# A change to a kernel

A Trainium2 kernel in raw Bass. Each change is traced through the code before it is run; then its result is given, and at the end why.

## The inputs

From the reference program:

~~~python
D_MODEL = 1024
BATCH = 1
SEQ = 1024
DEPTH = 1
D_PLE = 256
D_MIX = D_MODEL
ATTN_HEADS = 8
HEAD_DIM = 64
D_ATTN = ATTN_HEADS * HEAD_DIM
POOL_WINDOWS = (2, 4, 8, 16)
POOL_GROUPS = len(POOL_WINDOWS)
D_POOL = D_MIX - D_ATTN
POOL_CH = D_POOL // POOL_GROUPS
D_IN = 3 * D_ATTN + ATTN_HEADS + D_POOL
D_FF = int(math.ceil(8 * D_MODEL / 3 / 256) * 256)
Q_BLOCK = 128
RMS_EPS = 1e-6
DEPTH_2 = 2
CHUNK = 64
MEM_LEN = 256
MEM_HEADS = 4
MEM_W = MEM_HEADS * HEAD_DIM
MIX_W = D_MODEL
BR_W = MIX_W - MEM_W
A_HEADS = BR_W // HEAD_DIM
B_HEADS = BR_W // (2 * HEAD_DIM)
LORA_W = 64
LORA_A = 64
N_A = DEPTH_2 // 2
N_B = DEPTH_2 - N_A
A_SHIFT = 3 * BR_W + LORA_W + LORA_A
A_IN = A_SHIFT + BR_W + 2 * MEM_W
B_IN = 2 * BR_W + 2 * MEM_W
NORM_EPS = 1e-6
LNX_EPS = 64e-5
_drawn_inputs = setup_inputs
def setup_inputs(seed=0):
    out = dict(first_inputs(seed))
    for name, value in second_inputs(seed + 1).items():
        if name != "x":
            out[name + "_2"] = value
    return out
def setup_inputs(seed=0):
    import zlib
    import numpy as np
    out = dict(_drawn_inputs(seed))
    spreads = {}
    factors = {'mem_norm_2': 8.0,
     'a_w2_2': 8.398,
     'a_lnx_b_2': 13.529,
     'b_lam_k1_2': 4.654,
     'b_subln_2': 15.966,
     'a_a0_2': 6.11,
     'a_k_k_2': 6.032,
     'a_k_a_2': 4.831,
     'a_lnx_w_2': 4.992,
     'kv_norm_2': 3.589}
    for name, (base, spread) in spreads.items():
        noise = np.random.default_rng([zlib.crc32(name.encode()), seed]).standard_normal(out[name].shape)
        drawn = base * np.exp(spread * noise) if base else spread * noise
        out[name] = __import__('jax').numpy.asarray(drawn.astype(out[name].dtype))
    for name, factor in factors.items():
        out[name] = (out[name] * factor).astype(out[name].dtype)
    return out
~~~

## The kernel

This version passes the check below. Parts that the changes do not touch are left out, as marked.

~~~python
import itertools
import math
from contextlib import ExitStack
import numpy as np
import concourse.bass as bass
import concourse.mybir as mybir
F32 = mybir.dt.float32
F32R = mybir.dt.float32r
F16 = mybir.dt.float16
I32 = mybir.dt.int32
ALU = mybir.AluOpType
ACT = mybir.ActivationFunctionType
AX = mybir.AxisListType
P = 128
D = 1024
S = 1024
KT = D // P
ST = S // P
HALF = 512
# ... lines 20 to 28 left out
FT = FF // P
PLE = 256
MEM = 256
# ... lines 32 to 48 left out
    def __init__(self, sem, table, first):
        self.sem, self.table, self.first, self.n = sem, table, first, 0
    def up(self, event, by=1):
        self.n += by
        assert not self.first or event not in self.table, event
        self.table[event] = self.n
        return self.sem, by
    def at(self, event):
        if self.first:
            return self.sem, self.table.get(event, 1)
        return self.sem, self.table[event]
# ... lines 60 to 69 left out
    def __init__(self, shared, name):
        self.shared, self.name = shared, name
    def up(self, event, by=1):
        return self.shared.up((self.name, event), by)
    def at(self, event):
        return self.shared.at((self.name, event))
class Signals:
    def __init__(self, nc, ctx, known):
        self.nc, self.ctx, self.known, self.by_name = nc, ctx, known, {}
        self.first = "built" not in known
# ... lines 80 to 92 left out
class Kernel:
    X, XH, XL, RING = 0, 8192, 16384, 24576
    SLOTS, SLOT = 4, 2048
    CONST = RING + SLOTS * SLOT
    F = CONST + 2432
    COLS = 53200
    R = F + 15360
    def __init__(self, nc, ctx, A, out, known):
# ... lines 101 to 105 left out
        self.ps = ctx.enter_context(nc.psum_tensor("ps", [P, 8, HALF], F32))
        self.x = self.at(self.X, KT, S)
        self.scratch = {n: nc.dram_tensor(n, shape, F32).ap() for n, shape in (
            ("negc", [ATT_H, S]), ("xs", [P, KT, S]), ("gates", [P, KT, S]), ("memkv", [2, P, 1024]))}
        self.n_ids, self.n_banks, self.product_banks = 0, 0, 4
        self.free = {}
        self.act_set = None
        self.col = self.CONST
        self.ident, self.ones, self.block64 = self.const(P), self.const(P), self.const(P)
        self.n_vec = sum(n for _, n in VEC_ROWS)
        self.vecs = self.const(self.n_vec)
        self.vec, at = {}, 0
# ... lines 118 to 121 left out
        self.rtok, self.carry = self.const(ST, 4), self.const(32)
        self.low = self.const(CH)
        self.up_col = self.col
        self.up, self.upi, self.eye = self.const(CH), self.const(CH), self.const(CH)
# ... lines 126 to 169 left out
    def bank_free(self, pe, b, n=1):
# ... lines 171 to 178 left out
    def __init__(self, k):
        self.k, self.s, self.id = k, k.s, k.new_id()
    def plan(self):
        pass
    def sp(self, sp):
        pass
    def pe(self, pe):
        pass
    def act(self, act):
        pass
    def dve(self, dve):
        pass
# ... lines 191 to 194 left out
    def __init__(self, k, one=False):
        super().__init__(k)
        self.one = one
class Ring(Step):
    def __init__(self, k, slots):
        super().__init__(k)
        self.slots = slots
# ... lines 202 to 234 left out
    def __init__(self, k, **events):
        super().__init__(k)
        self.events = events
    def wait(self, engine, name):
        for signal, event in self.events.get(name, ()):
            engine.wait_ge(*self.s[signal].at(event))
    def sp(self, sp):
        self.wait(sp, "sp")
    def pe(self, pe):
        self.wait(pe, "pe")
    def act(self, act):
        self.wait(act, "act")
    def dve(self, dve):
        self.wait(dve, "dve")
    def pool(self, pool):
        self.wait(pool, "pool")
class Squares:
    def __init__(self, k, col, n):
        self.bufs, self.n = [k.at(col + j * HALF, HALF) for j in range(n)], 0
        self.had = [None] * n
    def turn(self, event):
# ... lines 256 to 260 left out
    def __init__(self, k):
        super().__init__(k)
        self.rows = k.at(k.R, 2, P)
# ... lines 264 to 269 left out
        at = 0
# ... lines 271 to 290 left out
    def act(self, act):
        act.wait_ge(*self.s.made.at("ones"))
class Vectors(Step):
    def __init__(self, k, begin):
        super().__init__(k)
        self.rows = begin.rows
    def pe(self, pe):
        k, s, ps = self.k, self.s, self.k.ps
# ... lines 299 to 302 left out
        k.free[3] = ("step_dve", "vecs")
    def dve(self, dve):
        k, s, ps = self.k, self.s, self.k.ps
        dve.wait_ge(*s.turn.at("vecs"))
        dve.tensor_copy(k.vecs, ps[:, 3, 0:k.n_vec]).then_inc(*s.step_dve.up("vecs"))
# ... lines 308 to 312 left out
        at = k.R
# ... lines 314 to 374 left out
    def __init__(self, hi, lo, ready):
        self.hi, self.lo, self.ready, self.waited = hi, lo, ready, set()
# ... lines 377 to 382 left out
    def __init__(self, k, i, row, dma, junk, hi, lo, col, n_cols=D):
        super().__init__(k)
        self.i, self.row, self.dma, self.junk, self.hi, self.lo = i, row, dma, junk, hi, lo
        self.n = n_cols // P
        self.ss, self.r = col[:, 0:1], col[:, 1:2]
        self.bank = 4 + 2 * (i % 2)
# ... lines 389 to 391 left out
        act.activation(self.junk, self.row, ACT.Square, accum_out=self.ss).then_inc(*s.row_sq.up(self.id))
# ... lines 393 to 397 left out
    def dve(self, dve):
        k, s = self.k, self.s
        dve.wait_ge(*s.row_r.at(self.id))
        dve.tensor_scalar(self.row, self.row, self.r, None, ALU.mult).then_inc(*s.row_scaled.up(self.id))
class TurnRow(Step):
    def __init__(self, k, row):
        super().__init__(k)
        self.row = row
    def pe(self, pe):
        k, s, row = self.k, self.s, self.row
# ... lines 408 to 413 left out
        k.free[row.bank] = k.free[row.bank + 1] = ("lo_of_x_dve", row.id)
class SplitRow(Step):
    def __init__(self, k, row):
        super().__init__(k)
        self.row = row
    def turned(self):
        return self.k.banks(self.row.bank).rearrange("p (a b) -> p a b", a=self.row.n)
    def act(self, act):
        s, row = self.s, self.row
        act.wait_ge(*s.turn.at(row.id))
        act.copy(row.hi, self.turned()).then_inc(*s.hi_of_x.up(row.id))
    def dve(self, dve):
        s, row = self.s, self.row
        dve.wait_ge(*s.hi_of_x.at(row.id))
        dve.tensor_tensor(row.lo, self.turned(), row.hi.bitcast(F32), ALU.subtract).then_inc(*s.lo_of_x_dve.up(row.id))
class Rsqrt(Step):
    def __init__(self, k, acc, out, bank, width, summed):
        super().__init__(k)
        self.acc, self.out, self.bank, self.width, self.summed = acc, out, bank, width, summed
        self.n = acc.shape[1]
# ... lines 434 to 438 left out
        k.free[self.bank] = ("step_act", (self.id, "ln"))
# ... lines 440 to 447 left out
    def __init__(self, k, tiles, acc, waits=()):
        super().__init__(k)
        self.tiles, self.acc, self.waits = tiles, acc, waits
        self.turns, self.squares = {}, k.sq_x
        self.summed = self.id, len(tiles) - 1
# ... lines 453 to 457 left out
        for name, event in self.waits:
# ... lines 459 to 472 left out
    def __init__(self, k, src, nk, n, gain=None):
        self.k, self.s, self.src, self.nk, self.n, self.gain = k, k.s, src, nk, n, gain
        self.id = k.new_id()
# ... lines 476 to 478 left out
        k, at = self.k, self.k.RING + slot * self.k.SLOT
        self.slot, self.before = slot, before
# ... lines 481 to 487 left out
    def __init__(self, k, w):
        super().__init__(k)
        self.w = w
# ... lines 491 to 496 left out
    def __init__(self, k, w):
        super().__init__(k)
        self.w = w
# ... lines 500 to 505 left out
    def __init__(self, k, w):
        super().__init__(k)
        self.w = w
# ... lines 509 to 515 left out
    def dve(self, dve):
        s, w = self.s, self.w
        dve.wait_ge(*s.w_hi.at(w.id))
        dve.tensor_tensor(w.lo, w.raw, w.hi.bitcast(F32), ALU.subtract).then_inc(*s.w_lo.up(w.id))
class Product(Step):
    def __init__(self, k, w, x, evict, i, h=0, n=HALF, col=0):
# ... lines 522 to 525 left out
        self.bank = k.next_bank()
        self.out = k.ps[:, self.bank, 0:n]
        w.last = self.id
# ... lines 529 to 531 left out
        self.bank = bank
# ... lines 533 to 550 left out
        k.free[self.bank] = self.evict.freed(self)
    def act(self, act):
        self.evict.act(act, self)
    def dve(self, dve):
        self.evict.dve(dve, self)
    def pool(self, pool):
        self.evict.pool(pool, self)
    def sp(self, sp):
        self.evict.sp(sp, self)
# ... lines 560 to 563 left out
        self.bank = k.next_bank()
# ... lines 565 to 568 left out
        self.bank = bank
# ... lines 570 to 590 left out
        k.free[self.bank] = self.evict.freed(self)
    def act(self, act):
        self.evict.act(act, self)
    def dve(self, dve):
        self.evict.dve(dve, self)
class Part(Step):
    def __init__(self, k, of, units, act_later=False):
        super().__init__(k)
        self.of, self.at, self.weights, self.act_later = of, units, of.weights, act_later
        self.first, self.last = units[0] == 0, units[-1] == of.units() - 1
# ... lines 601 to 604 left out
    def pe(self, pe):
        self.of.pe(pe, self.at)
    def dve(self, dve):
        if self.last:
            self.of.dve(dve)
    def act(self, act):
        if self.last and not self.act_later:
            self.of.act(act)
class Evict:
    def __init__(self, k, dst, scale=1.0):
        self.k, self.s, self.dst, self.scale = k, k.s, dst, scale
# ... lines 616 to 619 left out
    def act(self, act, st):
        if st.h == 0:
            act.wait_ge(*self.s.linear.at(st.id))
            act.activation(self.dst(st.i)[:, st.span], st.out, ACT.Copy, scale=self.scale).then_inc(*self.s.copied_act.up(st.id))
    def dve(self, dve, st):
        if st.h:
            dve.wait_ge(*self.s.linear.at(st.id))
            dve.tensor_scalar(self.dst(st.i)[:, st.span], st.out, self.scale, None, ALU.mult).then_inc(*self.s.copied_dve.up(st.id))
    def pool(self, pool, st):
        pass
    def sp(self, sp, st):
        pass
class EvictNormed(Evict):
    def __init__(self, k, dst, r, rstd_ids, scale=None):
        super().__init__(k, dst, scale)
        self.r, self.rstd_ids = r, rstd_ids
    def freed(self, st):
        return "copied_dve", st.id
    def act(self, act, st):
        pass
# ... lines 640 to 648 left out
    def __init__(self, k, dst, r=None, rtok_ids=None):
        super().__init__(k, dst)
        self.r, self.rtok_ids = r, rtok_ids
    def freed(self, st):
        return ("tokens_dve" if st.j % 2 else "tokens_act"), st.id
    def act(self, act, st):
        if st.j % 2 == 0:
            act.wait_ge(*self.s.linear.at(st.id))
            act.activation(self.dst(st.j), st.out, ACT.Copy, scale=self.r(st.j) if self.r else 1.0).then_inc(*self.s.tokens_act.up(st.id))
# ... lines 658 to 663 left out
class EvictSquares(Evict):
    def __init__(self, k, dst, acc, gain):
        super().__init__(k, dst)
        self.acc, self.gain = acc, gain
        self.id, self.turns, self.n, self.squares = k.new_id(), {}, [0, 0], k.sq_out
    def summed(self, h, n=KT):
        return self.id, h, n - 1
# ... lines 671 to 693 left out
    def __init__(self, k, dst, bias):
        super().__init__(k, dst)
        self.bias = bias
    def freed(self, st):
        return "copied_dve", st.id
    def act(self, act, st):
        pass
    def sp(self, sp, st):
        if st.h == 0:
            b = self.k.A["b_forget"].rearrange("l h -> (l h)").rearrange("(h o) -> h o", o=1)
            sp.dma_start(self.bias, b).then_inc(*self.s.dma_bias.up("b_forget", 16))
# ... lines 705 to 710 left out
class EvictShift(Evict):
    def __init__(self, k, dst, zt, dz, mu, r, rstd_ids):
        super().__init__(k, dst)
        self.zt, self.dz, self.mu, self.r, self.rstd_ids = zt, dz, mu, r, rstd_ids
        self.seq = []
# ... lines 716 to 719 left out
    def act(self, act, st):
        pass
    def dve(self, dve, st):
# ... lines 723 to 740 left out
        dve.scalar_tensor_tensor(self.dst(j)[:, st.span], dz, self.mu[:, j:j + 1], zt[:, 1:HALF + 1],
                                 ALU.mult, ALU.add).then_inc(*s.shifted.up(st.id))
class EvictStore(Evict):
    def __init__(self, k, bufs, r, rstd_ids, row, count):
        super().__init__(k, None)
        self.bufs, self.r, self.rstd_ids, self.row = bufs, r, rstd_ids, row
        self.seq = count
# ... lines 748 to 753 left out
    def dve(self, dve, st):
# ... lines 755 to 757 left out
        dve.wait_ge(*s.rstd.at(self.rstd_ids[st.h]))
# ... lines 759 to 765 left out
    def sp(self, sp, st):
        s, n = self.s, self.seq.index(st.id)
        sp.wait_ge(*s.stage_silu.at(st.id))
        sp.dma_start(self.k.scratch["gates"][:, self.row + st.i, st.span], self.buf(st)).then_inc(*s[f"dma_stage{n % 2}"].up(st.id, 16))
class EvictGate(EvictStore):
    def __init__(self, k, bufs, gated, r, rstd_ids, row, count):
        super().__init__(k, bufs, r, rstd_ids, row, count)
        self.gated = gated
    def dve(self, dve, st):
# ... lines 775 to 777 left out
        dve.wait_ge(*s.rstd.at(self.rstd_ids[st.h]))
# ... lines 779 to 787 left out
    def pool(self, pool, st):
# ... lines 789 to 792 left out
        pool.tensor_tensor(self.buf(st), self.buf(st), self.gated, ALU.add).then_inc(*s.stage_gated.up(st.id))
    def sp(self, sp, st):
        s, n = self.s, self.seq.index(st.id)
        sp.wait_ge(*s.stage_gated.at(st.id))
        sp.dma_start(self.k.scratch["gates"][:, self.row + st.i, st.span], self.buf(st)).then_inc(*s[f"dma_stage{n % 2}"].up(st.id, 16))
class Gated(Step):
    def __init__(self, k, of):
        super().__init__(k)
        self.of = of
    def act(self, act):
        self.of.act(act)
    def pool(self, pool):
        self.of.pool(pool)
    def sp(self, sp):
        self.of.sp(sp)
class EvictEmbedding(Evict):
    def __init__(self, k, e, e_events, bufs):
        super().__init__(k, None)
        self.e, self.e_events, self.bufs = e, e_events, bufs
        self.seq = []
# ... lines 813 to 825 left out
    def dve(self, dve, st):
        s, k, b = self.s, self.k, self.buf(st)
        name, event = self.e_events(st.i, st.h)
# ... lines 829 to 832 left out
        dve.tensor_tensor(k.x[:, st.i, st.span], k.x[:, st.i, st.span], b, ALU.add).then_inc(*s.gated.up(st.id))
class Residual(Step):
    def __init__(self, k, key, j, h, y=None, r=None, rstd_id=None, x_op=None, acc=None, x_events=None, waits=None, alone=False):
        super().__init__(k)
        self.key, self.j, self.h, self.y, self.r, self.rstd_id, self.x_op, self.acc = key or self.id, j, h, y, r, rstd_id, x_op, acc
        self.x_events, self.waits = x_events or (lambda q: ("x_added_dve" if alone else "x_added", (self.key, q))), waits or (lambda q: ())
# ... lines 839 to 845 left out
    def pool(self, pool):
        k, s, j, q = self.k, self.s, self.j, self.j - 2
        if self.y is not None and j < KT and not self.alone:
            pool.wait_ge(*s.y_scaled.at((self.key, j)))
            pool.tensor_tensor(k.x[:, j, self.span], k.x[:, j, self.span], self.y[:, j, self.span], ALU.add).then_inc(*s.x_added.up((self.key, j)))
# ... lines 851 to 854 left out
    def act(self, act):
# ... lines 856 to 858 left out
        for name, event in self.waits(j):
            act.wait_ge(*s[name].at(event))
        name, event = self.x_events(j)
        act.wait_ge(*s[name].at(event))
        act.copy(self.x_op.hi[j][:, self.span], k.x[:, j, self.span]).then_inc(*s.hi_of_x.up((self.key, j)))
# ... lines 864 to 868 left out
    def dve(self, dve):
        k, s, j, q = self.k, self.s, self.j, self.j - 2
        if self.y is not None and j < KT:
            y = self.y[:, j, self.span]
            if j == 0:
                dve.wait_ge(*s.rstd.at(self.rstd_id))
            dve.tensor_tensor(y, y, self.r, ALU.mult).then_inc(*s.y_scaled.up((self.key, j)))
        if self.x_op and q >= 0:
# ... lines 877 to 880 left out
            if self.acc is not None and q:
# ... lines 882 to 884 left out
                dve.tensor_tensor(self.acc, self.acc, self.turns[q][0], ALU.add).then_inc(*s.sq_added.up((self.key, q)))
        if self.y is not None and j < KT and self.alone:
            dve.wait_ge(*s.y_scaled.at((self.key, j)))
            dve.tensor_tensor(k.x[:, j, self.span], k.x[:, j, self.span], self.y[:, j, self.span], ALU.add).then_inc(*s.x_added_dve.up((self.key, j)))
def residual(k, h, **how):
# ... lines 890 to 897 left out
    def __init__(self, k, z, a, one, copied):
        super().__init__(k)
        self.z, self.a, self.one, self.copied = z, a, one, copied
# ... lines 901 to 923 left out
class Pooling(Step):
    def __init__(self, k, u, sums, inv, pw, mix, copied):
        super().__init__(k)
        self.u, self.sums, self.inv, self.pw, self.mix, self.copied = u, sums, inv, pw, mix, copied
    def sp(self, sp):
        w = self.k.A["w_pool"].rearrange("l g a b -> (l g a) b").rearrange("(g a) b -> a g b", a=P)
        sp.dma_start(self.pw, w).then_inc(*self.s.dma_pool.up("w_pool", 16))
# ... lines 931 to 939 left out
        for name, event in self.copied:
# ... lines 941 to 947 left out
    def group_dve(self, dve, g):
# ... lines 949 to 953 left out
        while step < win:
            to = bufs[0]
            bufs.reverse()
            dve.tensor_tensor(to[:, LEAD:], cur[:, LEAD:], cur[:, LEAD - step:LEAD + S - step],
                              ALU.add).then_inc(*s.step_dve.up(("sum", g, step)))
# ... lines 959 to 973 left out
    def __init__(self, k, of, g):
        super().__init__(k)
        self.of, self.g = of, g
    def dve(self, dve):
        dve.wait_ge(*self.s.step_dve.at("sums"))
        self.of.group_dve(dve, self.g)
class PoolProduct(Step):
    def __init__(self, k, of, g):
        super().__init__(k)
        self.of, self.g, self.bank = of, g, 4 + 2 * (g % 2)
# ... lines 984 to 993 left out
        k.free[self.bank] = k.free[self.bank + 1] = ("pool_scaled", g)
# ... lines 995 to 999 left out
class Scaled(Step):
    def __init__(self, k, tiles, r, rstd_id):
        super().__init__(k)
        self.tiles, self.r, self.rstd_id = tiles, r, rstd_id
    def dve(self, dve):
        s = self.s
        dve.wait_ge(*s.rstd.at(self.rstd_id))
# ... lines 1007 to 1009 left out
class MixSplit(Step):
    def __init__(self, k, key, j, q, h, src, op, factor, waits):
        super().__init__(k)
        self.q, self.key, self.j, self.h, self.src, self.op, self.factor, self.waits = q, key or self.id, j, h, src, op, factor, waits
        self.span = slice(h * HALF, (h + 1) * HALF)
# ... lines 1015 to 1027 left out
    def act(self, act):
        s, j, span = self.s, self.j, self.span
        if j is not None:
# ... lines 1031 to 1035 left out
            act.copy(self.op.hi[j][:, span], self.src[j][:, span]).then_inc(*s.hi_of_x.up((self.key, j)))
# ... lines 1037 to 1047 left out
class EvictHidden(Evict):
# ... lines 1049 to 1056 left out
    def act(self, act, st):
# ... lines 1058 to 1063 left out
        else:
# ... lines 1065 to 1067 left out
            act.copy(self.hi[n % 2][:, st.span], g).then_inc(*s.g_hi.up((n, h)))
    def dve(self, dve, st):
# ... lines 1070 to 1072 left out
        if st.i % 2 == 0:
            dve.wait_ge(*s.rstd.at(self.rstd_ids[h]))
# ... lines 1075 to 1085 left out
class Down(Step):
    def __init__(self, k, ws, hidden, y, p, o, h, squares=None):
# ... lines 1088 to 1090 left out
        self.bank = 4 + self.id % 4
# ... lines 1092 to 1111 left out
        k.free[self.bank] = ("y_added", (self.p, self.o, self.h))
    def dve(self, dve):
# ... lines 1114 to 1117 left out
        else:
            dve.wait_ge(*s.y_added.at((self.p - 1, self.o, self.h)))
            dve.tensor_tensor(y, y, self.out, ALU.add).then_inc(*s.y_added.up((self.p, self.o, self.h)))
# ... lines 1121 to 1133 left out
class PleRows(Step):
    def __init__(self, k, rows, events):
        super().__init__(k)
        self.rows, self.events = rows, events
    def sp(self, sp):
        s = self.s
        for name, event in self.events:
            sp.wait_ge(*s[name].at(event))
        sp.dma_start(self.rows, self.k.A["p"].rearrange("l b s d -> (l b s) d").rearrange("(i p) d -> p i d", p=P)).then_inc(*s.dma_p.up("p", 16))
class PleTurn(Step):
    def __init__(self, k, rows, f, h, op):
        super().__init__(k)
        self.rows, self.f, self.h, self.op, self.bank = rows, f, h, op, (2 * f + h) % 4
        self.span = slice(h * HALF, (h + 1) * HALF)
    def pe(self, pe):
# ... lines 1149 to 1153 left out
        ins.then_inc(*s.turn.up(self.id))
        k.free[self.bank] = ("lo_of_x_dve", self.id)
    def act(self, act):
        k, s = self.k, self.s
        act.wait_ge(*s.turn.at(self.id))
        act.copy(self.op.hi[self.f][:, self.span], k.ps[:, self.bank, :]).then_inc(*s.hi_of_x.up(self.id))
# ... lines 1160 to 1164 left out
class ScaleEmbedding(Step):
    def __init__(self, k, e, j, h, r, rstd_id):
        super().__init__(k)
        self.e, self.j, self.h, self.r, self.rstd_id = e, j, h, r, rstd_id
        self.span = slice(h * HALF, (h + 1) * HALF)
    def pool(self, pool):
        s = self.s
        pool.wait_ge(*s.rstd.at(self.rstd_id))
        e = self.e[self.j][:, self.span]
        pool.tensor_tensor(e, e, self.r, ALU.mult).then_inc(*s.e_scaled.up((self.j, self.h)))
class RowRstd(Step):
    def __init__(self, k, acc, h, bank, summed):
        super().__init__(k)
        self.acc, self.h, self.bank, self.summed = acc, h, bank, summed
        self.out = k.rtok[:, 4 * h:4 * h + 4, 0]
    def pe(self, pe):
        k, s = self.k, self.s
        pe.wait_ge(*s.sq_added.at(self.summed))
        k.bank_free(pe, self.bank)
        for j in range(4):
            ins = pe.matmul(k.ps[:, self.bank, j:j + 1], self.acc[:, j * P:(j + 1) * P], k.ones[:, 0:1], start=True, stop=True)
        ins.then_inc(*s.sq_total.up(self.id))
        k.free[self.bank] = ("step_act", (self.id, "ln"))
    def act(self, act):
# ... lines 1189 to 1191 left out
        act.activation(self.out, k.ps[:, self.bank, 0:4], ACT.Ln, bias=k.eps, scale=1.0 / D).then_inc(*s.step_act.up((self.id, "ln")))
        act.wait_ge(*s.step_act.at((self.id, "ln")))
        act.activation(self.out, self.out, ACT.Exp, scale=-0.5).then_inc(*s.rtok.up(self.id))
        act.wait_ge(*s.rtok.at(self.id))
class Dma(Step):
    def __init__(self, k, out, src, name, events=()):
        super().__init__(k)
        self.out, self.src, self.name, self.events = out, src, name, events
    def event(self):
        return self.name, self.id
    def sp(self, sp):
        s = self.s
        for name, event in self.events:
            sp.wait_ge(*s[name].at(event))
        sp.dma_start(self.out, self.src).then_inc(*s[self.name].up(self.id, 16))
class Store(Step):
    def __init__(self, k, i, rows, events):
        super().__init__(k)
        self.i, self.row, self.events, self.bank = i, rows[:, i % 4, :], events, 4 + 2 * (i % 2)
    def pe(self, pe):
        k, s, i = self.k, self.s, self.i
        for name, event in self.events:
            pe.wait_ge(*s[name].at(event))
        k.bank_free(pe, self.bank)
        if i > 1:
            pe.wait_ge(*s.stored_act.at(i - 2))
            pe.wait_ge(*s.stored_dve.at(i - 2))
# ... lines 1219 to 1224 stand in the diff
        if i > 3:
            act.wait_ge(*s[f"dma_out{i % 4}"].at(i - 4))
        act.copy(self.row[:, 0:HALF], k.ps[:, self.bank, :]).then_inc(*s.stored_act.up(i))
    def dve(self, dve):
        k, s, i = self.k, self.s, self.i
        dve.wait_ge(*s.turn.at(self.id))
        if i > 3:
            dve.wait_ge(*s[f"dma_out{i % 4}"].at(i - 4))
        dve.tensor_copy(self.row[:, HALF:D], k.ps[:, self.bank + 1, :]).then_inc(*s.stored_dve.up(i))
    def sp(self, sp):
# ... lines 1235 to 1240 stand in the diff
                sp.wait_ge(*s[f"dma_out{j % 4}"].at(j))
class Attention:
    def __init__(self, k, n, q, keys, v, out, sc, pt, on, nkeys, bias, diff=False, out_banks=2, ready=lambda i, iq: ()):
        self.k, self.s, self.id = k, k.s, k.new_id()
        self.n, self.q, self.keys, self.v, self.out, self.nkeys, self.bias, self.diff = n, q, keys, v, out, nkeys, bias, diff
        self.out_banks, self.ready, self.waited = out_banks, ready, set()
        self.sc = k.at(sc, 4, S)
        self.pt = [k.at(at, HALF) for at in pt]
        self.on, self.diag = (k.at(on, 2, P), None) if diff else (None, k.at(on, 2, 2, P))
        self.heads = 1 if diff else 2
        self.per_pair = sum(self.of_tile(iq) for iq in range(ST))
        self.outs = {self.out_group(i, iq) for i in range(n) for iq in range(ST)} if diff else set()
# ... lines 1253 to 1257 left out
    def steps(self, fill=lambda t, place: []):
        part = lambda kind, t, *more: [kind(self.k, self, *divmod(t, ST), *more)]
        last = self.n * ST - 1
        out = part(Scores, 0) + part(Biased, 0) + part(Exponentials, 0)
        for t in range(last + 1):
# ... lines 1263 to 1265 left out
            if t < last:
                out += part(Scores, t + 1) + part(Biased, t + 1)
            out += fill(t, 0) + fill(t, 1)
            for n in range(len(self.groups(*divmod(t, ST))) + 1):
# ... lines 1270 to 1285 left out
    def steps_across(self, fill=lambda t, place: []):
        last = self.n * ST - 1
# ... lines 1288 to 1316 left out
        after = divmod(min(i * ST + iq + 1, self.n * ST - 1), ST)
# ... lines 1318 to 1333 left out
    def __init__(self, k, of, i, iq):
        super().__init__(k)
        self.of, self.i, self.iq = of, i, iq
class Alone(Step):
    def __init__(self, k, step, engine):
        super().__init__(k)
        self.step, self.engine = step, engine
    def sp(self, sp):
        if self.engine == "sp":
            self.step.sp(sp)
    def pe(self, pe):
        if self.engine == "pe":
            self.step.pe(pe)
    def act(self, act):
        if self.engine == "act":
            self.step.act(act)
    def dve(self, dve):
        if self.engine == "dve":
            self.step.dve(dve)
# ... lines 1353 to 1355 left out
class Scores(AttentionStep):
    def sp(self, sp):
        if self.iq == 0:
            self.of.bias.sp_pair(sp, self.of, self.i)
    def pool(self, pool):
        self.of.bias.pool_scores(pool, self.of, self.i, self.iq)
    def pe(self, pe):
        k, s, of, i, iq = self.k, self.s, self.of, self.i, self.iq
        nk = of.nkeys(iq)
        for name, event in of.ready(i, iq):
            if (name, event) not in of.waited:
                of.waited.add((name, event))
# ... lines 1368 to 1381 left out
class Biased(AttentionStep):
    def __init__(self, k, of, i, iq, heads=(0, 1)):
        super().__init__(k, of, i, iq)
        self.heads = heads
    def dve(self, dve):
# ... lines 1387 to 1390 left out
        for h in self.heads:
            s4 = of.stat(iq, h)
            dve.wait_ge(*s.scored.at((of.id, i, iq, h)))
            add, event = of.bias.bias(of, i, iq, h)
# ... lines 1395 to 1402 left out
    def __init__(self, k, of, i, iq, heads=(0, 1)):
        super().__init__(k, of, i, iq)
        self.heads = heads
# ... lines 1406 to 1412 left out
class Normalise(AttentionStep):
    def dve(self, dve):
# ... lines 1415 to 1421 left out
        if of.diff:
# ... lines 1423 to 1426 left out
            dve.scalar_tensor_tensor(of.sc[:, a, 0:nk], of.sc[:, b, 0:nk], s1[:, 0:1], of.sc[:, a, 0:nk],
                                     ALU.mult, ALU.add).then_inc(*s.combined.up((of.id, i, iq, 0)))
class Values(AttentionStep):
    def __init__(self, k, of, i, iq, n):
        super().__init__(k, of, i, iq)
        g, w = of.groups(i, iq), of.heads
        self.turned, self.valued = g[n * w:n * w + w], g[n * w - w:n * w] if n else []
# ... lines 1434 to 1456 left out
        k.free[b] = ("scaled_out", (of.id, i, iq))
# ... lines 1458 to 1472 left out
    def act(self, act):
        k, s, of = self.k, self.s, self.of
        for g, h, first, m in self.turned:
            if of.copied(g) == "pt_act":
# ... lines 1477 to 1479 left out
                act.copy(of.pt[g % len(of.pt)][:, 0:m * P], k.ps[:, 4 + g % 2, 0:m * P]).then_inc(*s.pt_act.up((of.id, g)))
# ... lines 1481 to 1496 left out
class TurnOut(AttentionStep):
# ... lines 1498 to 1500 left out
    def pe(self, pe):
# ... lines 1502 to 1505 left out
        pe.transpose(to, of.on[:, iq % 2, :], k.ident).then_inc(*s.turned_out.up((of.id, i, iq)))
        k.free[b] = ("out_copied", (of.id, i, iq))
    def act(self, act):
# ... lines 1509 to 1511 left out
        act.copy(of.out(i, iq), src).then_inc(*s.out_copied.up((of.id, i, iq)))
# ... lines 1513 to 1521 left out
class Spread(AttentionStep):
# ... lines 1523 to 1530 left out
        k.free[b] = ("scaled_out", (of.id, i, iq))
    def act(self, act):
        k, s, of, i, iq = self.k, self.s, self.of, self.i, self.iq
        act.wait_ge(*s.spread.at((of.id, i, iq)))
        act.copy(of.diag[:, iq % 2, 0, :], k.ps[:, of.out_bank(iq), P:2 * P]).then_inc(*s.spread_copied.up((of.id, i, iq)))
# ... lines 1536 to 1541 left out
class ForgetBiasRows:
    def __init__(self, k, at, bufs):
        self.k, self.s = k, k.s
        self.cb, self.bb = k.at(at, 2, S), [k.at(b, S) for b in bufs]
        self.masked, self.made = None, set()
    def load(self, sp, i):
        sp.dma_start(self.cb, self.k.scratch["negc"][2 * i:2 * i + 2, :].partition_broadcast(P)).then_inc(*self.s.dma_cb.up(("cb", i), 16))
    def sp_pair(self, sp, att, i):
        if i:
            sp.wait_ge(*self.s.bias_made.at((i - 1, ST - 1, 1)))
# ... lines 1552 to 1571 left out
    def __init__(self, k, bias, att):
        super().__init__(k)
        self.bias, self.att = bias, att
    def sp(self, sp):
        self.bias.load(sp, 0)
    def pool(self, pool):
        self.bias.pool_scores(pool, self.att, 0, 0)
class AlibiStrip:
    def __init__(self, k, strip):
        self.k, self.s, self.strip = k, k.s, strip
# ... lines 1582 to 1585 left out
    def dve_pair(self, dve, att, i):
        s = self.s
        if i:
            dve.wait_ge(*s.biased.at((att.id, i - 1, ST - 1, 1)))
# ... lines 1590 to 1597 left out
        self.k, self.s, self.id = k, k.s, k.new_id()
# ... lines 1599 to 1613 left out
    def __init__(self, k, of, t):
        super().__init__(k)
        self.of, self.t = of, t
        self.i, self.iq = divmod(t, ST)
# ... lines 1618 to 1648 left out
class MemoryTurn(Step):
    def __init__(self, k, of, t):
        super().__init__(k)
        self.of, self.t = of, t
# ... lines 1653 to 1661 left out
    def act(self, act):
# ... lines 1663 to 1666 left out
        act.copy(of.pt[:, 2 * (t % 2), :], k.ps[:, 4, 0:2 * P]).then_inc(*s.pt_act.up(of.key(t)))
# ... lines 1668 to 1693 left out
        k.free[b] = ("out_copied", of.key(t))
# ... lines 1695 to 1718 left out
    def __init__(self, k, key, sq, rs12):
        super().__init__(k)
        self.key, self.sqs, self.n2 = key, sq, rs12[0:12, :]
# ... lines 1722 to 1768 left out
        self.rhs, self.g, self.st = buf(), buf(), buf()
# ... lines 1770 to 1784 left out
    def bank(self, b, n=BT, w=CH):
# ... lines 1786 to 1808 left out
    def sp(self, sp):
        pass
    def pe(self, pe):
        k, s, ps = self.k, self.s, self.k.ps
# ... lines 1813 to 1824 left out
    def act(self, act):
        self.run_parts("ACT", dict(L=lambda m: self.low_rank_act(act, m), E=lambda m: self.elementwise_act(act, m), P=lambda m: self.products_act(act, m),
                            I=lambda m: self.inverse_act(act, m), S=lambda m: self.state_act(act, m)))
    def dve(self, dve):
        k, s, ps = self.k, self.s, self.k.ps
# ... lines 1830 to 1855 left out
        name, event = self.k.free[b]
# ... lines 1857 to 1965 left out
        k.free[3] = ("bonus", m)
# ... lines 1967 to 1974 left out
        k.free[0] = k.free[1] = ("lr", (m, 1))
# ... lines 1976 to 1979 left out
        k.free[2] = k.free[3] = ("ak", m)
# ... lines 1981 to 1994 left out
        both = k.ps[:, 0:2, 0:6 * CH].rearrange("p c (a b) -> p c a b", a=3)
# ... lines 1996 to 2051 left out
        k.free[b] = ("inv_x0", m)
# ... lines 2053 to 2071 left out
        k.free[b] = ("inv_rest", m)
# ... lines 2073 to 2076 left out
        k.free[bt] = ("inv", m)
# ... lines 2078 to 2123 left out
        k.free[0] = ("rhs", m)
# ... lines 2125 to 2129 left out
        k.free[1] = ("g", m)
# ... lines 2131 to 2135 left out
        k.free[2] = ("state_added", m)
# ... lines 2137 to 2196 left out
class HeadScale(NormStep):
# ... lines 2198 to 2214 left out
    def dve(self, dve):
# ... lines 2216 to 2221 left out
        for p in self.pairs:
            y = of.y[:, p, self.span]
            dve.wait_ge(*s.step_dve.at(("head", h, p)))
            dve.scalar_tensor_tensor(y, y, k.vec["a_lnx_b_2"][:, p:p + 1], of.bonus[:, p, self.span],
                                     ALU.add, ALU.add).then_inc(*s.step_dve.up(("headed", h, p)))
class SubNorm:
    def __init__(self, k, mix, sub):
        self.k, self.mix, self.sub = k, mix, sub
        self.banks = [[2, 3, 4, 5, 6, 7], [2, 3, 4, 5, 6, 7]]
# ... lines 2231 to 2272 left out
    def __init__(self, k, rwkv):
        super().__init__(k)
        self.wa2 = rwkv.wa2
# ... lines 2276 to 2279 left out
    def pe(self, pe):
        pe.wait_ge(*self.s.dma_lora.at("a2"))
class Reset(Step):
    def __init__(self, k, reset, centre):
        super().__init__(k)
        self.reset, self.centre = reset, centre
# ... lines 2286 to 2292 left out
    def __init__(self, k, at):
        super().__init__(k)
        self.lam = [k.at(at + 64 * j, HD) for j in range(4)]
# ... lines 2296 to 2299 left out
class Lambda(Step):
# ... lines 2301 to 2315 left out
    def dve(self, dve):
        s, lam, e = self.s, self.lam, self.e
        dve.wait_ge(*s.dma_lam.at("k2"))
        for j in range(2):
            dve.tensor_tensor(lam[2 * j], lam[2 * j], lam[2 * j + 1], ALU.mult).then_inc(*s.step_dve.up(("lam", j)))
            dve.wait_ge(*s.step_dve.at(("lam", j)))
            dve.tensor_reduce(e[j], lam[2 * j], AX.X, ALU.add).then_inc(*s.step_dve.up(("lam_sum", j)))
# ... lines 2323 to 2331 left out
class LoraTanh(Step):
    def __init__(self, k, lora, last):
        super().__init__(k)
        self.lora, self.last = lora, last
    def act(self, act):
        act.wait_ge(*self.s.shifted.at(self.last))
# ... lines 2338 to 2349 left out
def two_passes(k, make, evict, x, n=KT):
# ... lines 2351 to 2353 left out
    second = [Product(k, again[i - n + Kernel.SLOTS] if i >= n - Kernel.SLOTS else make(i), x, evict, i, 1) for i in reversed(range(n))]
# ... lines 2355 to 2358 left out
def weave(main, *extra):
# ... lines 2360 to 2366 left out
def by(n, steps, at):
    return [(at + j // n, steps[j:j + n]) for j in range(0, len(steps), n)]
# ... lines 2369 to 2371 left out
    def __init__(self, k, w, x, evict, i, h, col, events):
        super().__init__(k, w, x, evict, i, h, col=col)
        self.events = events
# ... lines 2375 to 2382 left out
def mixer(k):
    A, F, X, V = k.A, k.F, k.X, k.vec
# ... lines 2385 to 2390 left out
    rows = [RowNorm(k, i, k.at(X + i * D, D), (f"dma_x{i}", 0), k.at(F + i * D, D), row_hi[:, :, toks[i]], row_lo[:, :, toks[i]],
# ... lines 2392 to 2438 left out
    acc = k.halves(F + 14336)
# ... lines 2440 to 2449 left out
    for layer in range(2):
        g, w, to = V["mem_norm_2"][:, layer * KT:(layer + 1) * KT], A["w_mem_kv_2"][layer], kv[layer]
        ev = Evict(k, lambda i, to=to: to[:, i * MEM:(i + 1) * MEM])
# ... lines 2453 to 2461 left out
    ev = EvictSquares(k, lambda i: y[:, i, :], acc, V["g_mix_post"])
    first, second = two_passes(k, lambda i: columns(k, w_out, i * P, gain=gains), ev, op)
# ... lines 2464 to 2471 left out
class TurnX(Step):
    def __init__(self, k, i, row, dma, events):
        super().__init__(k)
        self.i, self.row, self.dma, self.events, self.bank = i, row, dma, events, 4 + 2 * (i % 2)
    def pe(self, pe):
# ... lines 2477 to 2481 left out
        ins.then_inc(*s.turn.up(("xt", self.i)))
        k.free[self.bank], k.free[self.bank + 1] = ("xt_act", self.i), ("xt_dve", self.i)
    def act(self, act):
# ... lines 2485 to 2487 left out
        act.wait_ge(*s.turn.at(("xt", i)))
        act.copy(k.x[:, 0:4, i * P:(i + 1) * P], k.ps[:, self.bank, :].rearrange("p (a b) -> p a b", a=4)).then_inc(*s.xt_act.up(i))
    def dve(self, dve):
# ... lines 2491 to 2493 left out
        dve.wait_ge(*s.turn.at(("xt", i)))
        dve.tensor_copy(k.x[:, 4:8, i * P:(i + 1) * P], k.ps[:, self.bank + 1, :].rearrange("p (a b) -> p a b", a=4)).then_inc(*s.xt_dve.up(i))
def chain(k, ev, y, acc, second, extra=(), back=None):
    r = k.halves(k.R)
    op = Operand(k.hi, k.lo, None)
    norms = [Rsqrt(k, acc[h], acc[h], 4 + h, D, ev.summed(h)) for h in range(2)]
    chains = [residual(k, h, y=y, r=acc[h], rstd_id=norms[h].id, x_op=op, acc=r[h], alone=True) for h in range(2)]
    op.ready = split_ready(chains)
    rows = [RowRstd(k, r[h], h, 6 + h, (chains[h][0].key, KT - 1)) for h in range(2)]
    rs = [Rsqrt(k, r[h], r[h], 6 + h, D, (chains[h][0].key, KT - 1)) for h in range(2)]
    k.xs, k.r, k.rstd_ids, k.row_ids, k.keys = op, r, [st.id for st in rs], [st.id for st in rows], [c[0].key for c in chains]
    there = [[After(k, dve=[back[h]])] if back else [] for h in range(2)]
    yield from weave(second, *extra, (1, [norms[0]]), (2, there[0]), *by(2, chains[0], 2), (7, [rows[0], rs[0]]))
    k.late = [(0, [norms[1]] + there[1]), (1, chains[1][:3]), (2, chains[1][3:6]), (3, chains[1][6:8]), (4, chains[1][8:] + [rows[1], rs[1]])]
def feed_forward(k):
    A, F, V = k.A, k.F, k.vec
    w = [flat(A[n]) for n in ("w_ffn_gate", "w_ffn_up")]
    w_down = flat(A["w_ffn_down"]).rearrange("(k p) n -> p k n", p=P)
    y, acc = k.at(F, KT, S), k.halves(F + 14336)
    hidden = EvictHidden(k, F + 8192, k.r, k.rstd_ids)
    squares = EvictSquares(k, None, acc, V["g_ffn_post"])
    x, late, last = k.xs, k.late, FT // 2 - 1
# ... lines 2516 to 2525 left out
    rows = k.at(k.XL + 4 * S, ST, PLE)
    pt = Operand(k.hi[6:8], k.lo[6:8], None)
    turn = [PleTurn(k, rows, f, h, pt) for h in range(2) for f in range(2)]
# ... lines 2529 to 2532 left out
    norms = [Rsqrt(k, acc[h], acc[h], 4 + h, D, squares.summed(h)) for h in range(2)]
    adds = [residual(k, h, y=y, r=acc[h], rstd_id=norms[h].id) for h in range(2)]
# ... lines 2535 to 2554 left out
    first, second = two_passes(k, lambda i: columns(k, flat(A["w_ple_gate"]), i * P), gate, op)
# ... lines 2556 to 2571 left out
def layer_a(k):
    A, F, X, V = k.A, k.F, k.X, k.vec
# ... lines 2574 to 2576 left out
    x, gain, late = k.xs, V["pre_norm_2"][:, 0:KT], k.late
# ... lines 2578 to 2605 left out
    rwkv.fills_ring, centre = True, k.at(F + 17408, P)
    end = Join(k)
    end.fills_ring = True
    yield from [Join(k), RwkvSetup(k, rwkv), KeyNorms(k, key, rwkv.sqs, rwkv.rs12), Join(k),
                After(k, act=stored, dve=stored, pool=stored), Reset(k, rwkv.reset, centre), rwkv]
    fetch = gates_fetch(k, 0, stored + [("e_bb", NCH // 2 - 1)])
    yield from [fetch, end]
    yield from finish_layer(k, 0, stored, HeadNorm(k, r, v, centre), fetch)
def gates_fetch(k, h, events):
    return Dma(k, k.at(k.XL, KT, S)[:, :, span_of(h)], k.scratch["gates"][:, :, span_of(h)], f"dma_x{2 + h}", events)
def finish_layer(k, layer, stored, norm, fetch):
    A, F, X, V = k.A, k.F, k.X, k.vec
# ... lines 2618 to 2623 left out
    y, acc = k.at(F, KT, S), k.halves(F + 14336)
    ev = EvictSquares(k, lambda i: y[:, i, :], acc, V["post_norm_2"][:, layer * KT:(layer + 1) * KT])
    first, second = two_passes(k, lambda i: columns(k, A["w_out_2"][layer], i * P), ev, op)
    back = [Dma(k, k.x[:, :, span_of(h)], k.scratch["xs"][:, :, span_of(h)], f"dma_back{h}",
                [k.keep[h].event(), ("lo_of_x_dve", (splits[h][0].key, 4)), ("lo_of_x_pool", (splits[h][0].key, 5))]) for h in range(2)]
    for n, st in enumerate(first):
        st.take_bank(n % 2)
    parts = [range(2), range(2, 4), range(4, BT)]
    one, two = splits
    yield from [fetch[1], norm.begin(0, range(BT)), Prepare(k, one=True), *one[:2], Prepare(k, one=True)]
    yield from [norm.end(0, parts[0]), norm.end(0, parts[1]), *one[2:4], norm.end(0, parts[2]), *one[4:6], Prepare(k, one=True), *one[6:]]
    yield from weave(first, (1, [norm.begin(1, range(4)), *back[:1]]), (2, [norm.end(1, parts[0]), *two[:2]]),
                     (3, [norm.end(1, parts[1]), norm.begin(1, range(4, BT)), *two[2:4]]), (4, [norm.end(1, parts[2]), *two[4:6]]),
                     (5, two[6:8]), (6, two[8:]), (7, back[1:]))
# ... lines 2638 to 2650 stand in the diff
    q, key, v = k.at(X, BT, S), k.at(F, BT, S), k.at(F + 8192, ST, BR)
    q_mem, mem_kv = k.at(X, 2, S), k.at(X + 2048, 4, MEM)
    x, late, pre, kvn = k.xs, k.late, V["pre_norm_2"][:, KT:2 * KT], V["kv_norm_2"]
    k.keep = [Dma(k, k.scratch["xs"][:, :, span_of(h)], k.x[:, :, span_of(h)], f"dma_keep{h}", [("x_added_dve", (k.keys[h], KT - 1))])
              for h in range(2)]
    k.product_banks = 2
    ev_k = EvictNormed(k, lambda i: key[:, i, :], k.r, k.rstd_ids)
    ev_m = EvictNormed(k, lambda i: q_mem[:, i, :], k.r, k.rstd_ids, -0.125)
    jobs = [(w_kv, i * P, kvn, ev_k, i) for i in range(4)] + [(w_in, 2 * BR + i * P, pre, ev_m, i) for i in range(2)]
# ... lines 2660 to 2664 left out
    for col, n in ((0, HALF), (HALF, BR - HALF)):
        pieces = token_pieces(k, w_kv, BR + col, n, kvn)
        ev = EvictTokens(k, lambda j, col=col, n=n: v[:, j, col:col + n], lambda j: k.rtok[:, j, 0:1], k.row_ids)
        main += [TokenProduct(k, pieces, x, j, ev, n) for j in range(ST)]
# ... lines 2669 to 2674 left out
    yield from weave(main, (1, k.keep[:1]), *late, (5, k.keep[1:]), (8, [After(k, dve=kept), fetch]), *slots_at(11, memory.slots()))
    strip, lam_at = k.at(F + 16384, S), F + 17408
    rows = LambdaRows(k, lam_at)
    lam = Lambda(k, rows, lam_at, strip)
    free = [("rstd", k.rstd_ids[1])]
# ... lines 2680 to 2793 left out
def kernel(**inputs):
# ... lines 2795 to 2800 left out
    for _ in range(2):
        nc = _bacc.Bacc("TRN2", target_bir_lowering=False, num_devices=1)
        A = {n: nc.dram_tensor(f"in_{n}", arrays[f"in_{n}"].shape, _mybir.dt.float32, kind="ExternalInput").ap()
# ... lines 2804 to 2808 left out
~~~

## The check

Each version is built for the chip and then run in the instruction-level simulator with its race detector on. The run must end, and the outputs must be finite and agree with the reference within bounds. A version can fail by a data race, a semaphore race, a deadlock, NaN or inf, wrong values, a read of memory that it has not written, or a refusal by the build. The simulator fills memory that was never written with NaN and refuses most reads of bytes that still belong to an earlier tile. The race detector takes semaphore waits and drains, with what follows from them, as order. Queue order serves between TensorE's matmuls and transposes, except in the row-tile case below; on another engine it does not order a compute instruction's write after an earlier compute instruction's read, whatever the distance. It also counts as data races, when nothing orders them, two engines on one PSUM bank and 32-partition quadrant, reads included; two matmuls from different row tiles of one tiling mode into one bank and quadrant; and two Pool instructions in which different Q7 cores both read or both write the same 16 partitions, the cores being counted from each operand's start partition. A wait on an engine's compute instruction covers its earlier compute instructions. Most reads of SBUF or PSUM bytes last written under another tensor's name are refused, padding included.

## Change 1, to the kernel above

~~~diff
--- before.py
+++ after.py
@@ -1219,6 +1219,7 @@
         for f in range(KT):
             ins = pe.transpose(k.ps[:, self.bank + f // 4, (f % 4) * P:(f % 4 + 1) * P], k.x[:, f, i * P:(i + 1) * P], k.ident)
         ins.then_inc(*s.turn.up(self.id))
+        k.free[self.bank], k.free[self.bank + 1] = ("stored_act", i), ("stored_dve", i)
     def act(self, act):
         k, s, i = self.k, self.s, self.i
         act.wait_ge(*s.turn.at(self.id))
@@ -1235,6 +1236,49 @@
         k, s, i = self.k, self.s, self.i
         sp.wait_ge(*s.stored_act.at(i))
         sp.wait_ge(*s.stored_dve.at(i))
+        sp.dma_start(k.out.rearrange("b s d -> (b s) d")[i * P:(i + 1) * P, :], self.row).then_inc(*s[f"dma_out{i % 4}"].up(i, 16))
+class RowsOfX(Step):
+    def __init__(self, k, i, row, event):
+        super().__init__(k)
+        self.i, self.row, self.event = i, row, event
+    def pe(self, pe):
+        k, s, i = self.k, self.s, self.i
+        pe.wait_ge(*s[self.event[0]].at(self.event[1]))
+        k.bank_free(pe, 6, 2)
+        for f in range(KT):
+            ins = pe.transpose(k.ps[:, 6 + f // 4, (f % 4) * P:(f % 4 + 1) * P], k.x[:, f, i * P:(i + 1) * P], k.ident)
+        ins.then_inc(*s.turn.up(self.id))
+        k.free[6], k.free[7] = ("x_row_act", i), ("x_row_dve", i)
+    def act(self, act):
+        act.wait_ge(*self.s.turn.at(self.id))
+        act.copy(self.row[:, 0:HALF], self.k.ps[:, 6, :]).then_inc(*self.s.x_row_act.up(self.i))
+    def dve(self, dve):
+        dve.wait_ge(*self.s.turn.at(self.id))
+        dve.tensor_copy(self.row[:, HALF:D], self.k.ps[:, 7, :]).then_inc(*self.s.x_row_dve.up(self.i))
+class StoreNormed(Step):
+    def __init__(self, k, i, row, y, rstd, events):
+        super().__init__(k)
+        self.i, self.row, self.y, self.rstd, self.events, self.bank = i, row, y, rstd, events, 2 * (i - ST // 2)
+    def pe(self, pe):
+        k, s, i = self.k, self.s, self.i
+        for name, event in self.events:
+            pe.wait_ge(*s[name].at(event))
+        k.bank_free(pe, self.bank, 2)
+        for f in range(KT):
+            ins = pe.transpose(k.ps[:, self.bank + f // 4, (f % 4) * P:(f % 4 + 1) * P], self.y[:, f, i * P:(i + 1) * P], k.ident)
+        ins.then_inc(*s.turn.up(self.id))
+    def dve(self, dve):
+        k, s, i = self.k, self.s, self.i
+        dve.wait_ge(*s.rtok.at(self.rstd.id))
+        dve.wait_ge(*s.x_row_act.at(i))
+        dve.wait_ge(*s.x_row_dve.at(i))
+        dve.wait_ge(*s.turn.at(self.id))
+        for b in range(2):
+            row = self.row[:, b * HALF:(b + 1) * HALF]
+            dve.scalar_tensor_tensor(row, k.ps[:, self.bank + b, :], k.rtok[:, i, 0:1], row, ALU.mult, ALU.add).then_inc(*s.row_out.up((i, b)))
+    def sp(self, sp):
+        k, s, i = self.k, self.s, self.i
+        sp.wait_ge(*s.row_out.at((i, 1)))
         sp.dma_start(k.out.rearrange("b s d -> (b s) d")[i * P:(i + 1) * P, :], self.row).then_inc(*s[f"dma_out{i % 4}"].up(i, 16))
         if i == ST - 1:
             for j in range(ST - 4, ST):
@@ -2638,13 +2682,16 @@
     if layer == 0:
         yield from chain(k, ev, y, acc, second, back=[st.event() for st in back])
         return
-    norms = [Rsqrt(k, acc[h], acc[h], 4 + h, D, ev.summed(h)) for h in range(2)]
-    adds = [residual(k, h, y=y, r=acc[h], rstd_id=norms[h].id) for h in range(2)]
+    inverse = Rsqrt(k, acc[0], acc[0], 4, D, ev.summed(0))
+    adds = residual(k, 0, y=y, r=acc[0], rstd_id=inverse.id)
     rows = k.at(F + 8192, 4, D)
-    store = [Store(k, i, rows, [("x_added", (adds[i // 4][0].key, KT - 1))] if i % 4 == 0 else []) for i in range(ST)]
-    there = [After(k, pool=[st.event()]) for st in back]
-    yield from weave(second, (1, [norms[0], there[0]]), *by(2, adds[0], 2), (6, store[:2]), (7, store[2:4]))
-    yield from [norms[1], there[1], *adds[1], *store[4:]]
+    store = [Store(k, i, rows, [("x_added", (adds[0].key, KT - 1))] if i == 0 else []) for i in range(4)]
+    late = [k.at(at, D) for at in (F + 12288, F + 13312, F + 15360, F + 16896)]
+    of_x = [RowsOfX(k, 4 + j, late[j], back[1].event()) for j in range(4)]
+    rstd = RowRstd(k, acc[1], 1, 6, ev.summed(1))
+    last = [StoreNormed(k, 4 + j, late[j], y, rstd, [("copied_act", second[-1].id)] if j == 0 else []) for j in range(4)]
+    yield from weave(second, (1, [inverse, After(k, pool=[back[0].event()])]), *by(2, adds, 2), *by(1, of_x, 2), (6, store[:2]), (7, store[2:4]))
+    yield from [rstd, *last]
 def layer_b(k):
     A, F, X, V = k.A, k.F, k.X, k.vec
     w_in, w_kv = flat(A["b_w_in_2"]), A["w_kv_2"]
~~~

### Trace

1. The diff, in order.
   - `Store.pe` gains `k.free[self.bank], k.free[self.bank + 1] = ("stored_act", i), ("stored_dve", i)`; banks 4 and 5, or 6 and 7.
   - `RowsOfX` is new: PE transposes x into banks 6 and 7, ACT and DVE copy into a row; signals `x_row_act`, `x_row_dve`.
   - `StoreNormed` is new: PE transposes y into banks 0 to 7 by pairs, DVE forms `psum * rtok + row`, SP stores; signals `row_out`, `dma_out{i % 4}`. The final waits under `if i == ST - 1` now stand here.
   - In `finish_layer`, the second half loses its `Rsqrt`, `residual` and `Store` 4 to 7, and gains `late`, `of_x`, `rstd`, `last` and a new weave.

2. Arithmetic of the second half. Before, x took y times the inverse rms by channel tile, then was transposed. Now x is transposed into `row`, y is transposed into PSUM, and `row = psum * k.rtok[:, i, 0:1] + row`. After the transpose, tokens are partitions, so the factor must be one value per partition. `RowRstd(k, acc[1], 1, 6, ev.summed(1))` multiplies `self.acc[:, j * P:(j + 1) * P]` by `k.ones[:, 0:1]`, takes Ln with `1.0 / D` and Exp with -0.5, and writes `k.rtok[:, 4:8, 0]`. For i = 4, 5, 7 the reads are rtok 4, 5, 7. The values agree algebraically.

3. Operands of the DVE instruction: one PSUM tensor, one SBUF tensor, a [P, 1] SBUF scalar, all from partition 0. The Trainium skill page on PSUM allows VectorE at most one tensor input from PSUM, and pointer scalars do not count. Legal. The transposes and PSUM copies are fp32, one bank each.

4. Space. CONST = 24576 + 8192 = 32768, F = 35200, COLS = 53200, so F + 18000 is the end. The late rows are F+12288 to 13312, 13312 to 14336, 15360 to 16384, and 16896 to 17920. `y` ends at F+8192, `rows` at F+12288, and `acc` holds F+14336 to 15360. None of these overlap. The squares buffers and the SubNorm buffers stand in left-out lines, so their overlap cannot be tested.

5. Can a late row be read before it is complete? For i = 4, ACT writes columns 0 to 511 and DVE 512 to 1023. `StoreNormed.dve` waits `x_row_act`, `x_row_dve`, `rtok` and `turn` first. SP waits `row_out` at (i, 1), which covers (i, 0) on the same engine. Closed.

6. Can `dma_out` be met by the wrong increments? `dma_out0` receives 16 from i = 0 and 16 from i = 4, and these DMAs can now overlap. The only printed wait left is at 32 for j = 4, since `if i > 3` in `Store` no longer fires. A wait for 32 needs both full counts. Closed.

7. Is x half 1 ready? `RowsOfX.pe` waits `back[1].event()`, the DMA that writes `k.x[:, :, span_of(1)]`, at full count. The remaining adds touch only half 0. Closed. Is y ready for its transposes? `last[0]` waits `("copied_act", second[-1].id)`, and `rstd` waits `sq_added` of the last tile of half 1. The body of `EvictSquares` is left out; nothing printed contradicts the choice.

8. PSUM order in the tail. `RowRstd` takes bank 6 with `bank_free(pe, 6)`; the last mark there is `("stored_act", 3)` from the new line in `Store`. `last[2]` takes banks 4 and 5 with n = 2: marks `stored_act` 2 and `stored_dve` 2. `last[3]` takes 6 and 7: marks `(rstd.id, "ln")` and `stored_dve` 3. The tail is closed by the added line.

9. PSUM order inside the weave. `by(1, of_x, 2)` gives `of_x[0]` at 2, `of_x[1]` at 3, `of_x[2]` at 4, `of_x[3]` at 5. Between them `k.bank_free(pe, 6, 2)` waits both marks. After `of_x[3]` (i = 7): `k.free[6] = ("x_row_act", 7)` and `k.free[7] = ("x_row_dve", 7)`. At 6 come `store[0]` on banks 4 and 5, then `store[1]` on banks 6 and 7.

10. Does `store[1]` wait for the DVE read of bank 7? Its PE body is: events empty for i = 1; `k.bank_free(pe, self.bank)` with default `n=1`, hence bank 6 only, meaning `x_row_act` 7; `if i > 1:` is false. Then f = 4 to 7 write `k.ps[:, 7, ...]`. No line of this step waits `x_row_dve` 7, the read `dve.tensor_copy(self.row[:, HALF:D], self.k.ps[:, 7, :])`. ACT finishing says nothing of DVE.

11. Does an earlier wait on PE cover it? `store[0]` waits `("x_added", (adds[0].key, KT - 1))`. That Pool add waits `y_scaled` of (key, 7) on DVE, which covers DVE instructions before it. `by(2, adds, 2)` puts j = 6 and 7 at position 5, the same position as `of_x[3]`, and it stands before `by(1, of_x, 2)` in the argument list. With extras taken in argument order, DVE holds `y_scaled` 7 first and `x_row_dve` 7 after it. The wait then covers `x_row_dve` 4 to 6, but not 7. The body of `weave` is left out.

12. Other cover? A product between them may wait `w_lo` of its weights, a DVE signal, but it covers `x_row_dve` 7 only if that split is queued on DVE after the copy. The ring planning lines are left out. The bank mark of a product two or four places earlier belongs to an eviction queued before position 5 and gives no cover. `store[0]` takes bank 4, whose mark is an ACT event. No printed line supplies the order.

13. Consequence. PE transposing into bank 7 while DVE may still read bank 7, all four quadrants, is a write after read between two engines. The Trainium skill's PSUM page says that such a pair on one bank and quadrant collides and is not arbitrated. The detector asks for semaphore order, so actual spacing would not excuse it.

14. Weighing. The arithmetic, the output rows, the semaphore counts and the tail banks hold. The exposed place is `store[1]` on bank 7, which asks for bank 6 alone after a new step whose bank 7 reader is DVE. Escape would need a hidden order in `weave` or in the weight splits. The overlap of late rows with hidden buffers is a lesser doubt. The forecast is a data race on bank 7 between the transposes of `store[1]` and the DVE copy of `RowsOfX` 7.

Verdict before the run: it fails with a data race (chance of passing: 35 in 100).

### Result

The version failed with a data race.

~~~text
PsumBankConflict: PSUM bank conflict (core 0): PE WRITE(ps) and the earlier DVE READ(ps) both use PSUM bank 7, partitions 0-31, and nothing orders them: the earlier instruction is DVE instruction #2822 and engine PE is only synchronized with DVE instructions through #2821.
Prior Instruction I-31409 : DVE TensorCopy wait:S[s_turn]>=27 out=[dt.float32@sb_49_set+52608:[[53200, 128], [1, 512]]] in=[dt.float32@ps_set+3584:[[4096, 128], [1, 512]]]  update:S[s_x_row_dve]++1
Current Instruction I-20880 :  PE Matmult out=[dt.float32@ps_set+3584:[[4096, 128], [1, 128]]] in=[dt.float32@sb_49_set+32768:[[53200, 128], [1, 128]], dt.float32@sb_49_set+4224:[[53200, 128], [1, 128]]] start_tensor_calc=True stop_tensor_calc=True is_transpose=True tile_size=(128, 128) tile_position=(0, 0) 
  Fi
~~~

## Trying a fix

Step 10 found it. Output offset 3584 is bank 7; input 4224 is 4 * 1024 + 128, so `store[1]` at f = 4; DVE's output 52608 is the upper half of `late[3]`. DVE #2822 against #2821 confirms step 11's gap. `Store.pe` must ask for both banks.

~~~diff
--- before.py
+++ after.py
@@ -1213,5 +1213,5 @@
         for name, event in self.events:
             pe.wait_ge(*s[name].at(event))
-        k.bank_free(pe, self.bank)
+        k.bank_free(pe, self.bank, 2)
         if i > 1:
             pe.wait_ge(*s.stored_act.at(i - 2))
~~~

`store[1]` now also waits `x_row_dve` 7 before any write to bank 7. That copy depends only on `RowsOfX` 7, earlier on PE, so the wait should close no cycle. `store[0]` gains the older mark of bank 5, whose reader likely precedes it. No count or space changes. The left-out squares buffers under the late rows, and the `EvictSquares` event chosen for y, could still hide a second fault, but nothing printed points to one. Chance of passing: 83 in 100.

The patched version passed the check.

The run confirms that a wait on both banks' marks closes the fault and that no second one shows in the simulator; it was not run on a chip. This cures the fault, keeps the whole change and gives up the overlap of `store[1]` with the copy. "depends only on `RowsOfX` 7" is too narrow: the copy also queues behind earlier DVE work. The reader of bank 5 and the body of `bank_free`, which must wait on both marks for n = 2, rested on left-out lines.

## Why change 1 failed

The rule stands in the check and in the Trainium skill's PSUM page: a TensorE write and a VectorE read on one bank and quadrant must be ordered. Before the change no `RowsOfX` read bank 7 ahead of `Store`, and from i = 2 on the waits on i - 2 covered the reads of both banks by `Store` i - 2. What ordered earlier users stands in left-out lines. On a chip the two accesses, if they overlap, raise a collision error and the read can return wrong data.

The trace in hindsight. Steps 10 and 11 decided it, and both hold: the request for one bank, and the reach of the `x_added` wait.

Step 11 rested on the left-out body of `weave`, and step 12 on left-out ring planning and a guess about bank marks; the result shows that no hidden wait gave cover.

Step 4 left open the overlap of the late rows with buffers in left-out lines, and step 7 the choice of `copied_act` in the left-out `EvictSquares`. The patched version passes with neither altered, which settles both for the simulator only. The trace named no second fault, and none showed.

To carry over. When a new step brings another engine's reader to a bank, check that the next PE write to that bank is ordered after that reader, by the bank's own free mark or by another wait that covers it. A step that writes a pair of banks needs this for each of the two, first trips included, where waits such as those under `if i > 1` do not fire.
